# A change to a kernel

A Trainium2 kernel in raw Bass. Each change is traced through the code before it is run; then its result is given, and at the end why.

## The inputs

From the reference program:

~~~python
D_MODEL = 1024
BATCH = 1
SEQ = 256
DEPTH = 2
N_MIXERS = 3
GDN_DK = 128
GDN_DV = 128
GDN_HEADS = D_MODEL // GDN_DK
GDN_CONV = 4
GDN_CHUNK = 64
GDN_QK = GDN_HEADS * GDN_DK
GDN_V = GDN_HEADS * GDN_DV
GDN_IN = 2 * GDN_QK + 2 * GDN_V + 2 * GDN_HEADS
MOBA_DH = 128
MOBA_HEADS = D_MODEL // MOBA_DH
MOBA_BLOCK = 256
MOBA_TOPK = 3
MOBA_QBLOCK = 16
ROPE_THETA = 500000.0
ROPE_DIMS = MOBA_DH // 4
RET_DK = 256
RET_DV = 512
RET_HEADS = D_MODEL // RET_DK
RET_CHUNK = 128
XPOS_BASE = 10000.0
D_FF = ((8 * D_MODEL + 3 * 256 - 1) // (3 * 256)) * 256
DEEPNORM_ALPHA = (2 * DEPTH) ** 0.25
DEEPNORM_BETA = (8 * DEPTH) ** -0.25
LN_EPS = 1e-5
NORM_EPS = 1e-6
NEG_INF = -1e30
F32 = jnp.float32
DEPTH_2 = 1
GRID_W = 64
CTX_LEN = 256
FF_HALF = 2816
F_GROUPS = 4
F_GROUP_DIM = 128
F_WIDTH = F_GROUPS * F_GROUP_DIM
M_HEADS = 4
M_HEAD_DIM = 256
M_WIDTH = M_HEADS * M_HEAD_DIM
CONV_K = 3
CHUNK = 128
N_ADA = 9
EPS = 1e-6
COL_F = 0
COL_Q = COL_F + F_WIDTH
def setup_inputs(seed=0):
    out = dict(first_inputs(seed))
    for name, value in second_inputs(seed + 1).items():
        if name != "x":
            out[name + "_2"] = value
    return out
def setup_inputs(seed=0):
    import zlib
    import numpy as np
    out = dict(_drawn_inputs(seed))
    spreads = {}
    factors = {'a_norm_g': 21.558, 'conv_b_2': 40.029, 'head_g_2': 4.151}
    for name, (base, spread) in spreads.items():
        noise = np.random.default_rng([zlib.crc32(name.encode()), seed]).standard_normal(out[name].shape)
        drawn = base * np.exp(spread * noise) if base else spread * noise
        out[name] = jnp.asarray(drawn.astype(out[name].dtype))
    for name, factor in factors.items():
        out[name] = (out[name] * factor).astype(out[name].dtype)
    return out
~~~

## The kernel

This version passes the check below. Parts that the changes do not touch are left out, as marked.

~~~python
from contextlib import ExitStack
import numpy as np
import concourse.bass as bass
from concourse import mybir
F32 = mybir.dt.float32
F32R = mybir.dt.float32r
ALU = mybir.AluOpType
ACT = mybir.ActivationFunctionType
AX = mybir.AxisListType.X
P = 128
T = 256
TT = T // P
D = 1024
KD = D // P
FF = 2816
KF = FF // P
# ... lines 17 to 19 left out
CC = 256
CHUNK = KD * CC
RING = 3
G_HEADS = 8
G_CHUNK = 64
M_HEADS = 4
MD = 256
# ... lines 27 to 49 left out
COL_F, COL_Q, COL_K, COL_V, COL_O, COL_GATES = 0, 512, 1536, 2560, 3584, 4608
# ... lines 51 to 84 left out
    for name, (at, width) in TABLES.items():
# ... lines 86 to 91 left out
class Segment:
    def __init__(self, name, n, kind, src, k=KD, evicted=None):
        self.name, self.n, self.kind, self.src, self.k = name, n, kind, src, k
        self.evicted = evicted
        self.cut, self.bank, self.before = [0] * n, [0] * n, 0
def walk(q, body):
    for j in range(q.n):
        body(j, q.cut[j], q.bank[j])
def wait_from(eng, sem, value):
    if not isinstance(value, int) or value > 0:
        eng.wait_ge(sem, value)
def build(nc, A, out):
# ... lines 104 to 110 left out
    ah = sb("ah", [P, KD, T], F32R)
    al = sb("al", [P, KD, T], F32R)
    x0 = sb("x0", [P, TT, D])
    x1 = sb("x1", [P, TT, D])
    gb = sb("gb", [P, 2, D])
# ... lines 116 to 123 left out
    def at(name, kb, shape, dt=F32):
        size = int(np.prod(shape[1:])) * 4
        assert kb * 1024 + size <= ARENA * 1024, name
        return nc.alloc_sbuf_tensor_at(name, shape, dt, offset=base + int(kb * 1024))
# ... lines 128 to 132 left out
    xn = at("xn", 66, [P, TT, D])
    tadd = at("tadd", 74, [P, 2, 512])
    ps = [ctx.enter_context(nc.psum_tensor(f"ps{n}", [P, 512], F32)) for n in range(8)]
    def bank(n, a):
        return ps[n][:, :].rearrange("p (a b) -> p a b", a=a)
# ... lines 138 to 144 left out
    def S(name, value=None):
        old, ended = TAKES_OVER.get(name, (name, 0))
        if old not in sems:
            sems[old] = ctx.enter_context(nc.semaphore(old))
        return sems[old] if value is None else (sems[old], value + ended)
    def columns(w, off=0):
        v = w.rearrange("(k p) n -> p k n", p=P)
        def src(j, slot):
            dst = raw[:, slot, :].rearrange("p (k n) -> p k n", k=KD)
# ... lines 154 to 156 left out
    def gate_up(w):
        v = w.rearrange("(k p) n -> p k n", p=P)
        def src(j, slot):
            dst = raw[:, slot, :].rearrange("p (k h n) -> p k h n", k=KD, h=2)
            for h in range(2):
                yield dst[:, :, h, :], v[:, :, bass.ds(j * P + h * FF, P)]
        return src
    def rows(w):
        v = w.rearrange("(k p) n -> p k n", p=P)
        def src(j, slot):
            dst = raw[:, slot, :].rearrange("p (k n) -> p k n", k=2)
            for h in range(2):
                yield dst[:, h:h + 1, :], v[:, bass.ds(j * 2 + h, 1), :]
        return src
    def columns4(w):
        v = w.rearrange("(k p) n -> p k n", p=P)
        def src(j, slot):
            dst = raw[:, slot, 0:4 * CC].rearrange("p (k n) -> p k n", k=4)
# ... lines 175 to 177 left out
    def ada_columns(w):
        v = w.rearrange("(k p) n -> p k n", p=P)
        def src(j, slot):
            dst = raw[:, slot, :].rearrange("p (k n) -> p k n", k=2)
# ... lines 182 to 185 left out
    w_in = A["w_in_2"][0]
    segs = {}
    order = [
# ... lines 189 to 191 left out
        Segment("up0", KF, "B", gate_up(A["f_w13"][0]), evicted="hid"),
        Segment("down0", KF // 2, "W2", rows(A["f_w2"][0])),
        Segment("m_qkv", 12, "A", columns(A["b_w_qkv"][0]), evicted="taken_a"),
        Segment("m_out", 4, "A", columns(A["b_w_out"][0]), evicted="taken_d"),
        Segment("up1", KF, "B", gate_up(A["f_w13"][1]), evicted="hid"),
# ... lines 197 to 206 stand in the diff
        Segment("l_f", 2, "B", columns(w_in, COL_F), evicted="taken_a"),
        Segment("l_o", 4, "B", columns(w_in, COL_O), evicted="taken_a"),
        Segment("l_br", 8, "B", columns(w_in, COL_BR), evicted="taken_a"),
        Segment("four", 4, "B", columns4(A["w_four_2"][0]), k=4, evicted="taken_d"),
        Segment("mproj", 4, "B", columns(A["w_mproj_2"][0]), evicted="taken_d"),
# ... lines 212 to 216 left out
        segs[q.name] = q
# ... lines 218 to 221 left out
        q.cut[j] = c
# ... lines 223 to 238 left out
    def used(name, j):
        return S("used", segs[name].cut[j] + 1)
    def load_stream(sp):
        for r, (q, j) in enumerate(LOADS):
# ... lines 243 to 248 left out
            for dst, src in q.src(j, r % RING):
                sp.dma_start(dst, src).then_inc(S(f"landed{r % RING}"), 16)
    def cut_hi(act, c):
# ... lines 252 to 254 left out
        wait_from(act, *S("used", c - RING + 1))
        act.copy(whi[:, c % RING, :], raw[:, r % RING, :]).then_inc(S("hi_ready"), 1)
    def cut_lo(dve, c):
# ... lines 258 to 260 left out
        dve.tensor_tensor(wlo[:, c % RING, :], raw[:, r % RING, :], whi[:, c % RING, :].bitcast(F32),
                          ALU.subtract).then_inc(S("lo_ready"), 1)
    def cut_ahead(eng, c):
        if c + RING < len(CUTS):
            if eng is nc.scalar:
                cut_hi(eng, c + RING)
            else:
                cut_lo(eng, c + RING)
# ... lines 269 to 274 left out
    def products(pe, out_ap, pairs):
        last = None
        n = len(pairs)
# ... lines 278 to 284 stand in the diff
            slot = c % RING
            if q.kind == "W2":
                w = [p[:, slot, :].rearrange("p (k n) -> p k n", k=2) for p in (whi, wlo)]
                for kk in range(2):
                    k = 2 * j + kk
                    for tt in range(TT):
                        cols_ = slice(tt * P, tt * P + P)
                        for h in range(2):
                            n = slice(512 * h, 512 * h + 512)
                            for i, (x, y) in enumerate([(xh, w[0]), (xh, w[1]), (xl, w[0])]):
                                last = pe.matmul(ps[4 + 2 * tt + h][:, :], x[:, k, cols_], y[:, kk, n],
# ... lines 296 to 301 stand in the diff
            wl = wlo[:, slot, 0:q.k * CC].rearrange("p (k n) -> p k n", k=q.k)
            for f in range(2):
                pairs = []
                for k in range(q.k):
                    cols_ = slice(f * P, f * P + P)
                    if q.kind == "B":
                        pairs += [(wh[:, k, cols_], xh[:, k, :]), (wh[:, k, cols_], xl[:, k, :]),
                                  (wl[:, k, cols_], xh[:, k, :])]
                    else:
                        pairs += [(xh[:, k, cols_], wh[:, k, :]), (xh[:, k, cols_], wl[:, k, :]),
# ... lines 312 to 317 stand in the diff
    half_neg = sm(32)
    a_log, dt_bias = sm(8), sm(8)
    gate_bias = sm(16)
    two = lambda v, n: v.rearrange("(r c) -> r c", c=P)[0:n]
    b_in = A["b_in_2"][0]
# ... lines 323 to 348 left out
    def load_params(act):
        act.dma_start(table[:, :], A["table"]).then_inc(S("tables_in"), 16)
        act.dma_start(x0[:, :, :], A["x"][0].rearrange("(t p) d -> p t d", p=P)).then_inc(S("x_in"), 16)
# ... lines 352 to 355 left out
        act.dma_start(a_log, A["a_a_log"].broadcast_to([P, 8])).then_inc(S("params_in"), 16)
        act.dma_start(dt_bias, A["a_dt_bias"].broadcast_to([P, 8])).then_inc(S("params_in"), 16)
# ... lines 358 to 362 left out
    def params_pe(pe):
        pe.wait_ge(*S("tables_in", 16))
        pe.wait_ge(*S("params_in", 16 * N_PARAM_DMA))
        for g in range(4):
            n = GROUP_ROWS[g]
            last = pe.transpose(ps[3][:, g * P:g * P + n], prow[0:n, g, :], ident[0:n, 0:n])
        last.then_inc(S("cols_ps"), 1)
    def params_act(act):
        act.wait_ge(*S("cols_ps", 1))
        for g in range(4):
# ... lines 373 to 379 stand in the diff
                pe.wait_ge(*S("rows_ready", 2 * (n - 1) + tt + 1))
# ... lines 381 to 387 stand in the diff
        tt, kh = b // 2, b % 2
        return buf[:, 4 * kh:4 * kh + 4, tt * P:tt * P + P]
    def turn_act(act, n, last_of=None):
        for b in range(4):
            if n:
                act.wait_ge(*S("shifted", 4 * (n - 1) + b + 1))
                src = tadd[:, b % 2, :].rearrange("p (a b) -> p a b", a=4)
            else:
                act.wait_ge(*S("turned", b + 1))
                src = bank(4 + b, 4)
            if last_of:
                act.wait_ge(*used(last_of, segs[last_of].n - 1))
            act.copy(feat(ah, b), src).then_inc(S("act_hi"), 1)
    def turn_dve(dve, n, scale=None):
        def lo(b):
            dve.wait_ge(*S("act_hi", 4 * n + b + 1))
            src = tadd[:, b % 2, :].rearrange("p (a b) -> p a b", a=4) if n else bank(4 + b, 4)
            dve.tensor_tensor(feat(al, b), src, feat(ah, b).bitcast(F32), ALU.subtract)\
               .then_inc(S("act_lo"), 1)
        for b in range(4):
            if n:
                if b >= 2:
                    lo(b - 2)
                dve.wait_ge(*S("turned", 4 * n + b + 1))
# ... lines 412 to 418 stand in the diff
            lo(2)
            lo(3)
    def turn_pool(pool, n, shift):
        for b in range(4):
            pool.wait_ge(*S("scaled", 4 * (n - 1) + b + 1))
            v = tadd[:, b % 2, :].rearrange("p (a b) -> p a b", a=4)
            pool.tensor_tensor(v, v, shift(4 * (b % 2)).unsqueeze(2).to_broadcast([P, 4, P]),
                               ALU.add).then_inc(S("shifted"), 1)
# ... lines 427 to 429 left out
    def ln_sums_of_banks(dve, n, q):
        dve.wait_ge(*used(q.name, q.n - 1))
        dve.wait_ge(*S("ln_done", 2 * n))
        for tt in range(TT):
            for h in range(2):
# ... lines 435 to 438 left out
                dve.bn_stats(bn[:, tt, h, :], x0[:, tt, c]).then_inc(S("ln_stats"), 1)
# ... lines 440 to 442 left out
    def ln_sums_of_chunks(dve, n, q):
        for j in range(q.n):
            c = q.cut[j]
            cc = slice(CC * j, CC * j + CC)
            dve.wait_ge(*S("used", c + 1))
            wait_from(dve, *S("ln_done", 2 * n))
# ... lines 449 to 451 left out
            for tt in range(TT):
                dve.bn_stats(bn[:, tt, j, :], x0[:, tt, cc]).then_inc(S("lnc_stats"), 1)
# ... lines 454 to 475 left out
    def ln_affine_pool(pool, n, sem, count):
        for tt in range(TT):
# ... lines 478 to 482 left out
            pool.tensor_tensor(x0[:, tt, :], x0[:, tt, :], gb[:, 1, :], ALU.add)\
                .then_inc(S("ln_done"), 1)
    def ln_rows_load(act, n, g, b):
        if n:
            act.wait_ge(*S("ln_done", 2 * n))
        else:
            act.wait_ge(*S("ada_cols", ADA_PARTS))
        act.dma_start(gb[:, 0, :], g.broadcast_to([P, D])).then_inc(S("gb_in"), 16)
        act.dma_start(gb[:, 1, :], b.broadcast_to([P, D])).then_inc(S("gb_in"), 16)
    fh = at("fh", 0, [P, KF, T], F32R)
# ... lines 493 to 529 stand in the diff
            dve.tensor_tensor(f_act[:, j % RING, :], ps[b][:, T:2 * T], f_sig[:, j % RING, :], ALU.mult)\
               .then_inc(S("hid"), 1)
# ... lines 532 to 541 stand in the diff
    conv_y = at("conv_y", 61, [P, RING, 2 * T])
# ... lines 543 to 571 left out
    def over(mask):
        return mask.unsqueeze(1).to_broadcast([P, HG, P])
    def per_head(c):
        return c.unsqueeze(2).to_broadcast([P, HG, P])
    def small_weight_load(act, n, w, off):
        act.dma_start(g_raw[:, :, :], w.rearrange("(k p) n -> p k n", p=P)[:, :, off:off + 16])\
           .then_inc(S("gates_in"), 16)
    def small_weight_cut(dve, n):
        dve.wait_ge(*S("gates_in", 16 * (n + 1)))
        dve.tensor_copy(swh[:, :, :], g_raw[:, :, :]).then_inc(S("gates_cut"), 1)
# ... lines 582 to 589 stand in the diff
            for k in range(KD):
                pairs += [(ah[:, k, c], swh[:, k, :]), (ah[:, k, c], swl[:, k, :]),
                          (al[:, k, c], swh[:, k, :])]
            last = products(pe, ps[out_bank][:, 16 * tt:16 * tt + 16], pairs)
        last.then_inc(S("gates_ps"), 1)
    def gdn_in_pe(pe):
        pe.wait_ge(*S("act_lo", 4))
# ... lines 597 to 599 left out
    def gdn_in_act(act):
# ... lines 601 to 606 left out
        def body(j, c, b):
            act.wait_ge(*S("used", c + 1))
# ... lines 609 to 618 left out
        def body_z(j, c, b):
            act.wait_ge(*S("used", c + 1))
# ... lines 621 to 1057 left out
    def att_in_act(act):
        q = segs["m_qkv"]
        def body(j, c, b):
            act.wait_ge(*S("used", c + 1))
            if j >= 8:
                dst = a_v[:, :, CC * (j - 8):CC * (j - 8) + CC]
            else:
                dst = a_qk[:, :, bass.ds(j * CC, CC)]
# ... lines 1066 to 1128 left out
    def att_act(act):
# ... lines 1130 to 1134 left out
        def out_parts(h):
            act.wait_ge(*S("att_o", h + 1))
            wait_from(act, *S("o_lo", h - 1))
            act.copy(a_o[:, h % 2, :], ps[h % 2][:, 0:T]).then_inc(S("o_copy"), 1)
            act.wait_ge(*S("o_copy", h + 1))
            act.copy(ah[:, h, :], a_o[:, h % 2, :]).then_inc(S("o_hi"), 1)
        for h in range(8):
# ... lines 1142 to 1148 left out
            act.copy(a_pt[:, h % 2, :], ps[6 + h % 2][:, 0:384]).then_inc(S("pt"), 1)
# ... lines 1150 to 1224 left out
    def ada_row_act(act, part):
        act.wait_ge(*S("ada_used", 4 * part + 4))
        wait_from(act, *S("ada_cols", part - 1))
        act.copy(ada_row[:, part % 2, :], ada_bank(part)[:, 0:256]).then_inc(S("ada_row"), 1)
    def ada_sum_dve(dve, part):
        dve.wait_ge(*S("ada_cols", part + 1))
        dst = ada[:, 8 * part:8 * part + 8, :].rearrange("p (i f) w -> p f i w", f=2)
# ... lines 1232 to 1235 left out
    def mods_dve(dve):
        dve.wait_ge(*S("ada", ADA_PARTS))
        for i, (w, scale, _, g) in enumerate(MODS):
            dve.scalar_tensor_tensor(mod_g[:, i, :], ada[:, 8 * scale:8 * scale + 8, w], 1.0,
                                     col("norm_g", 8 * g, 8), ALU.add, ALU.mult).then_inc(S("mods"), 1)
# ... lines 1241 to 1246 stand in the diff
            .then_inc(S("ctx_in"), 16)
    def mod_scale(i):
        return lambda k: mod_g[:, i, k:k + 4]
# ... lines 1250 to 1279 stand in the diff
        act.wait_ge(*used(q.name, q.n - 1))
        for tt in range(TT):
            for h in range(2):
                act.activation(xn[:, tt, 512 * h:512 * h + 512], y(tt, h), ACT.Square,
                               accum_out=res_ss[:, tt, h:h + 1]).then_inc(S("res_sq"), 1)
    def res_pool(pool, n, x, w):
# ... lines 1286 to 1288 left out
        pool.tensor_scalar(res_rn, res_rn, 1.0 / D, EPS, ALU.mult, ALU.add).then_inc(S("res_a"), 1)
        pool.wait_ge(*S("res_a", 2 * n + 2))
        pool.tensor_tensor(res_rn, res_rn, half_neg[:, 0:2], ALU.pow).then_inc(S("res_rn"), 1)
        for tt in range(TT):
            pool.wait_ge(*S("res_scaled", 4 * n + 2 * tt + 2))
            pool.tensor_tensor(x[:, tt, :], x[:, tt, :], xn[:, tt, :], ALU.add).then_inc(S("res"), 1)
    def res_dve(dve, n, y):
        dve.wait_ge(*S("res_rn", n + 1))
        dve.wait_ge(*S("gate_row", 2 * n + 2))
        for tt in range(TT):
            for h in range(2):
                dve.scalar_tensor_tensor(xn[:, tt, 512 * h:512 * h + 512], y(tt, h),
# ... lines 1301 to 1306 stand in the diff
               .then_inc(S("rms_sq"), 1)
    def rms_pool(pool, n):
        for tt in range(TT):
            c = rms_ss[:, tt:tt + 1]
            pool.wait_ge(*S("rms_sq", 2 * n + tt + 1))
            pool.tensor_scalar(c, c, 1.0 / D, EPS, ALU.mult, ALU.add).then_inc(S("rms_mean"), 1)
            pool.wait_ge(*S("rms_mean", 2 * n + tt + 1))
            pool.tensor_tensor(c, c, half_neg[:, 0:1], ALU.pow).then_inc(S("rms_rn"), 1)
    def rms_dve(dve, n, x):
        for tt in range(TT):
            dve.wait_ge(*S("rms_rn", 2 * n + tt + 1))
            dve.tensor_scalar(xn[:, tt, :], x[:, tt, :], rms_ss[:, tt:tt + 1], None, ALU.mult)\
               .then_inc(S("rows_ready"), 1)
    def ffn_banks(tt, h):
        return ps[4 + 2 * tt + h][:, :]
    NH, W1 = M_HEADS, MD + 1
    kt = at("kt", 0, [P, KD, T])
    k_tok = at("k_tok", 8, [P, TT, D])
    v_aug = at("v_aug", 16, [P, TT, NH, W1])
# ... lines 1326 to 1339 stand in the diff
    m_state = sm(6).rearrange("p (d n) -> p d n", d=2)
    m_nlast, m_dec = (sm(4).rearrange("p (d n) -> p d n", d=2) for _ in range(2))
# ... lines 1342 to 1344 left out
    m_decb = m_cols[:, 64:80].rearrange("p (d n h) -> p d n h", d=2, n=2)
    m_den = sm(4)
# ... lines 1347 to 1353 stand in the diff
            slot = j % RING
            act.activation(dst[:, 2 * j:2 * j + 2, :].rearrange("p a t -> p (a t)"),
                           tap_y[:, slot, :], ACT.Silu).then_inc(S("conv3"), 1)
        for j in range(q.n):
            c = q.cut[j]
            slot, b = j % RING, q.bank[j]
            act.wait_ge(*S("used", c + 1))
            wait_from(act, *S("taps3", 6 * (4 * n + j - RING) + 6))
            for f in range(2):
                act.activation(tap_x[:, slot, T * f:T * f + T], ps[b][:, T * f:T * f + T],
                               ACT.Identity, bias=col("b_in", IN_COL[name] + 2 * j + f))\
                   .then_inc(S("tap_in" if f == 0 else "taken_a"), 1)
# ... lines 1366 to 1373 stand in the diff
            slot, i0 = j % RING, 6 * (4 * n + j)
            dve.wait_ge(*evicted(name, j))
            dve.wait_ge(*S("tap_in", 4 * n + j + 1))
            wait_from(dve, *S("conv3", 4 * n + j - RING + 1))
            k = TAP_COL[name] + 2 * j
            x = [tap_x[:, slot, T * f:T * f + T] for f in range(2)]
            y = [tap_y[:, slot, T * f:T * f + T] for f in range(2)]
            for f in range(2):
                dve.tensor_scalar(y[f], x[f], col("conv_w", 16 + k + f), col("conv_b", k + f),
                                  ALU.mult, ALU.add).then_inc(S("taps3"), 1)
            for f in range(2):
                dve.wait_ge(*S("taps3", i0 + f + 1))
                dve.scalar_tensor_tensor(y[f][:, 1:T], x[f][:, 0:T - 1], col("conv_w", k + f),
                                         y[f][:, 1:T], ALU.mult, ALU.add).then_inc(S("taps3"), 1)
            for f in range(2):
                dve.wait_ge(*S("taps3", i0 + f + 3))
# ... lines 1390 to 1395 stand in the diff
        for j in range(q.n):
            c = q.cut[j]
            dve.wait_ge(*S("used", c + 1))
            dve.tensor_tensor(v_aug[:, :, j, 0:MD], bank(q.bank[j], 2),
                              gb[:, 1, CC * j:CC * j + CC].unsqueeze(1).to_broadcast([P, TT, CC]),
                              ALU.add).then_inc(S("taken_d"), 1)
            cut_ahead(dve, c)
# ... lines 1403 to 1409 stand in the diff
        f = m_gate[:, :, :, 1, :]
        dve.tensor_scalar(m_mx, f, -1.0, 0.0, ALU.mult, ALU.max).then_inc(S("m_soft"), 1)
# ... lines 1412 to 1421 left out
    def tile_of(d, p):
# ... lines 1423 to 1429 stand in the diff
                pe.matmul(ps[4 + d][0:4, tt * P:tt * P + P], m_gate[:, tt, d, 0, :], ident,
# ... lines 1431 to 1436 left out
    def m_rows_dve(dve, n):
# ... lines 1438 to 1447 left out
        for p in range(2):
# ... lines 1449 to 1458 left out
            for d in range(2):
# ... lines 1460 to 1463 left out
                dve.tensor_tensor(m_state[0:4, d, p + 1:p + 2], last, m_rows[0:4, d, T + at_:T + at_ + 1],
                                  ALU.subtract).then_inc(S("m_next"), 1)
# ... lines 1466 to 1481 left out
        else:
            dve.tensor_copy(m_cols[:, 64:80], ps[6][:, 64:80]).then_inc(S("m_cols0"), 1)
            src = ps[6][:, 0:64].rearrange("p (d t c h) -> p (d t) c h", d=2, t=2, c=4)
            dst = m_cols[:, 0:64].rearrange("p (d t c h) -> p (d t) c h", d=2, t=2, c=4)
            dve.tensor_copy(dst[:, :, 0:2, :], src[:, :, 0:2, :]).then_inc(S("m_cols"), 1)
    def m_rows_act(act, n):
        act.wait_ge(*S("m_ddiff", n + 1))
        act.activation(m_dec[0:4, :, :], m_dec[0:4, :, :], ACT.Exp).then_inc(S("m_dec"), 1)
        for p in range(2):
            for d in range(2):
                at_ = tile_of(d, p) * P
                c = slice(at_, at_ + P)
                act.activation(m_wk[0:4, d, c], m_rows[0:4, d, c], ACT.Exp,
                               bias=m_nlast[0:4, d, p:p + 1]).then_inc(S("m_wk"), 1)
# ... lines 1496 to 1502 left out
    def m_cols_pe(pe, n):
        pe.wait_ge(*S("m_wk", 4 * n + 4))
# ... lines 1505 to 1517 left out
    def k_tok_pe(pe, n):
        for b in range(4):
            tt, kh = b // 2, b % 2
            pe.wait_ge(*S("conv3", 4 if n == 0 else 8))
            wait_from(pe, *S("k_tok", 4 * n + b - 1 if b > 1 else 0))
# ... lines 1523 to 1528 stand in the diff
    def k_tok_act(act, n):
        for b in range(4):
# ... lines 1531 to 1534 left out
            act.mul(k_tok[:, tt, 512 * kh:512 * kh + 512], ps[(3, 7)[b % 2]][:, :], MD ** -0.5)\
               .then_inc(S("k_tok"), 1)
    UPDATES = [(0, d, p, h) for p in range(2) for d in range(2) for h in range(NH)] + \
              [(1, d, 0, h) for d in range(2) for h in range(NH)]
    def update_pe(pe, u):
# ... lines 1540 to 1542 left out
        pe.wait_ge(*evicted(("c_v", "l_v")[n], 3))
        pe.wait_ge(*S("ones_col", 1))
# ... lines 1545 to 1550 left out
        last.then_inc(S("cell_ps"), 1)
    def update_act(act, u):
# ... lines 1553 to 1555 left out
        act.wait_ge(*S("k_tok", 4 * n + 4))
        wait_from(act, *S("cell_ps", u - 1))
        act.activation(kw[u % 2][:, :], k_tok[:, tt, h * MD:h * MD + MD], ACT.Copy,
                       scale=m_col[:, d, tt, 1, h:h + 1]).then_inc(S("kw"), 1)
    def update_dve(dve, u):
        n, d, p, h = UPDATES[u]
        dve.wait_ge(*S("cell_ps", u + 1))
# ... lines 1563 to 1571 left out
    def pass_pe(pe, s):
# ... lines 1573 to 1578 left out
        if s == 0:
            pe.wait_ge(*S("k_tok", 8))
# ... lines 1581 to 1628 left out
    def pass_dve(dve, s):
# ... lines 1630 to 1633 left out
        if s < 2:
            dve.wait_ge(*S("gate_ps", 4))
# ... lines 1636 to 1641 left out
        for h in range(NH):
# ... lines 1643 to 1646 left out
            dve.tensor_tensor(nq, nq, ps[1][:, 0:W1], ALU.add).then_inc(S("num"), 1)
# ... lines 1648 to 1652 left out
            dve.tensor_tensor(den, den, nq[:, MD:W1], ALU.max).then_inc(S("hden"), 1)
# ... lines 1654 to 1678 left out
    hmh, hml = at("hmh", 0, [P, KD, T], F32R), at("hml", 8, [P, KD, T], F32R)
# ... lines 1680 to 1683 left out
    def lat_in_act(act):
        for name, dst, func, b0 in (("l_f", xft, ACT.Identity, ("b_in", 0)),
# ... lines 1686 to 1688 left out
            for j in range(q.n):
                c = q.cut[j]
                act.wait_ge(*S("used", c + 1))
# ... lines 1692 to 1698 left out
    def head_norm_pool(pool):
# ... lines 1700 to 1705 left out
        pool.tensor_scalar(h_rn, h_rn, 1.0 / MD, EPS, ALU.mult, ALU.add).then_inc(S("hmean"), 1)
# ... lines 1707 to 1720 left out
    def merge_pe(pe):
# ... lines 1722 to 1742 left out
        for b in range(4):
            tt, kh = b // 2, b % 2
            pe.wait_ge(*S("hnorm", 1))
            for k in range(4):
                f = 4 * kh + k
                last = pe.transpose(ps[4 + b][:, k * P:k * P + P],
                                    hsum[:, tt, f // 2, (f % 2) * P:(f % 2) * P + P], ident)
            last.then_inc(S("hm_ps"), 1)
# ... lines 1751 to 1757 stand in the diff
        for half in range(2):
            for tt in range(TT):
                act.wait_ge(*S("zf_ps", 2 * half + tt + 1))
                wait_from(act, *S("yf_ps", half))
                act.copy(zf[:, tt, :, :].rearrange("p a b -> p (a b)"), ps[tt][:, :])\
                   .then_inc(S("zf"), 1)
            act.wait_ge(*S("yf_ps", half + 1))
            act.copy(yfh[:, 2 * half:2 * half + 2, :], bank(2, 2)).then_inc(S("yf"), 1)
        for b in range(4):
            act.wait_ge(*S("hm", b + 1))
            act.copy(feat(hmh, b), hm_tmp(b)).then_inc(S("hm_hi"), 1)
        skip_cuts(act, "four")
        q = segs["mproj"]
        for j in range(q.n):
            c = q.cut[j]
            act.wait_ge(*S("y_sum", j + 1))
# ... lines 1774 to 1779 stand in the diff
            act.wait_ge(*S("used", c + 1))
            act.copy(y_mix[:, :, CC * j:CC * j + CC], bank(q.bank[j], 2)).then_inc(S("taken_a"), 1)
            cut_ahead(act, c)
# ... lines 1783 to 1785 left out
    def merge_dve(dve):
# ... lines 1787 to 1807 left out
        for j in range(q.n):
            c = q.cut[j]
            dve.wait_ge(*S("used", c + 1))
# ... lines 1811 to 1814 left out
        for j in range(q.n):
            c = q.cut[j]
            y = sig_b[:, 8 + 2 * j:10 + 2 * j, :]
            dve.wait_ge(*S("used", c + 1))
            dve.tensor_tensor(y, bank(q.bank[j], 2), y, ALU.mult).then_inc(S("taken_d"), 1)
            dve.wait_ge(*evicted("mproj", j))
# ... lines 1821 to 1823 left out
            dve.tensor_tensor(al[:, 2 * j:2 * j + 2, :], y, ah[:, 2 * j:2 * j + 2, :].bitcast(F32),
                              ALU.subtract).then_inc(S("y_lo"), 1)
# ... lines 1826 to 1839 left out
    def _(pe):
# ... lines 1841 to 1850 left out
        pe.wait_ge(*S("act_lo", 8))
        ffn_pe(pe, 0)
        turn_pe(pe, 2, xn)
        att_in_pe(pe)
        att_pe(pe)
        pe.wait_ge(*S("o_lo", 8))
# ... lines 1857 to 1882 stand in the diff
        m_rows_pe(pe, 1)
# ... lines 1884 to 1888 left out
        pe.wait_ge(*S("num", 16))
# ... lines 1890 to 1899 stand in the diff
        small_weight_load(act, 0, A["a_w_in"][0], 4096)
        start_cuts(act)
        params_act(act)
        turn_act(act, 0)
# ... lines 1904 to 1913 left out
        turn_act(act, 2, "up0")
        att_in_act(act)
        att_act(act)
# ... lines 1917 to 1947 stand in the diff
        conv_act(act, "l_q", qt)
# ... lines 1949 to 1953 left out
        act.dma_start(tokt[:, :, :, :].rearrange("p a b c -> p (a b c)"), A["tok"])\
# ... lines 1955 to 1966 stand in the diff
            act.dma_start(out[tt * P:tt * P + P, :], x0[:, tt, :]).then_inc(S("out_done"), 16)
        act.wait_ge(*S("out_done", 32))
    @block.vector
    def _(dve):
# ... lines 1971 to 1984 left out
        turn_dve(dve, 2, scale_of("ln2_g", 0))
        att_in_dve(dve)
        att_dve(dve)
# ... lines 1988 to 2015 stand in the diff
        conv_dve(dve, "l_q")
# ... lines 2017 to 2029 left out
    def _(pool):
# ... lines 2031 to 2041 left out
        turn_pool(pool, 2, scale_of("ln2_b", 0))
        ln_affine_pool(pool, 1, "rows_ready", 2)
# ... lines 2044 to 2065 stand in the diff
        gate_rows_pool(pool, 2)
        res_pool(pool, 2, x0, 0)
        rms_pool(pool, 4)
        turn_pool(pool, 8, mod_shift(4))
# ... lines 2070 to 2072 left out
def kernel(**inputs):
# ... lines 2074 to 2079 left out
    A = {name: nc.dram_tensor("in_" + name, v.shape, F32, kind="ExternalInput").ap()
# ... lines 2081 to 2085 left out
~~~

## The check

Each version is built for the chip and then run in the instruction-level simulator with its race detector on. The run must end, and the outputs must be finite and agree with the reference within bounds. A version can fail by a data race, a semaphore race, a deadlock, NaN or inf, wrong values, a read of memory that it has not written, or a refusal by the build. The simulator fills memory that was never written with NaN and refuses most reads of bytes that still belong to an earlier tile. The race detector takes semaphore waits and drains, with what follows from them, as order. Queue order serves between TensorE's matmuls and transposes, except in the row-tile case below; on another engine it does not order a compute instruction's write after an earlier compute instruction's read, whatever the distance. It also counts as data races, when nothing orders them, two engines on one PSUM bank and 32-partition quadrant, reads included; two matmuls from different row tiles of one tiling mode into one bank and quadrant; and two Pool instructions in which different Q7 cores both read or both write the same 16 partitions, the cores being counted from each operand's start partition. A wait on an engine's compute instruction covers its earlier compute instructions. Most reads of SBUF or PSUM bytes last written under another tensor's name are refused, padding included.

## Change 1, to the kernel above

~~~diff
--- before.py
+++ after.py
@@ -197,10 +197,10 @@
         Segment("down1", KF // 2, "W2", rows(A["f_w2"][1])),
         Segment("up2", KF, "B", gate_up(A["w13_a_2"][0]), evicted="hid"),
         Segment("down2", KF // 2, "W2", rows(A["w2_a_2"][0])),
+        Segment("up3", KF, "B", gate_up(A["w13_a_2"][0]), evicted="hid"),
+        Segment("down3", KF // 2, "W2", rows(A["w2_a_2"][0])),
         Segment("c_k", 4, "B", columns(w_in, COL_K), evicted="taken_a"),
         Segment("c_v", 4, "A", columns(w_in, COL_V), evicted="taken_d"),
-        Segment("up3", KF, "B", gate_up(A["w13_a_2"][0]), evicted="hid"),
-        Segment("down3", KF // 2, "W2", rows(A["w2_a_2"][0])),
         Segment("l_k", 4, "B", columns(w_in, COL_K), evicted="taken_a"),
         Segment("l_v", 4, "A", columns(w_in, COL_V), evicted="taken_d"),
         Segment("l_q", 4, "B", columns(w_in, COL_Q), evicted="taken_a"),
@@ -278,7 +278,7 @@
         for i, (a, b) in enumerate(pairs):
             last = pe.matmul(out_ap, a, b, start=(i == 0), stop=(i == n - 1))
         return last
-    def stream_pe(pe, name, xh, xl):
+    def stream_pe(pe, name, xh, xl, more=lambda j: None):
         q = segs[name]
         def body(j, c, b):
             pe.wait_ge(*S("lo_ready", c + 1))
@@ -296,6 +296,7 @@
                                                  start=(k == 0 and i == 0),
                                                  stop=(k == KF - 1 and i == 2))
                 last.then_inc(S("used"), 1)
+                more(j)
                 return
             bank_free(pe, q, j)
             wh = whi[:, slot, 0:q.k * CC].rearrange("p (k n) -> p k n", k=q.k)
@@ -312,6 +313,7 @@
                                   (xl[:, k, cols_], wh[:, k, :])]
                 last = products(pe, ps[b][:, f * CC:f * CC + CC], pairs)
             last.then_inc(S("used"), 1)
+            more(j)
         walk(q, body)
     ident, ones = tab("ident"), tab("ones")
     eps_col = sm(1)
@@ -373,7 +375,9 @@
             n = GROUP_ROWS[g]
             last = act.copy(cols[:, g, 0:n], ps[3][:, g * P:g * P + n])
             last.then_inc(S("cols_ready"), 1)
+    TURN_BANK = (4, 4, 4, 4, 0, 0, 0, 4, 4)
     def turn_pe(pe, n, src):
+        bank0 = TURN_BANK[n]
         for b in range(4):
             tt, kh = b // 2, b % 2
             if n:
@@ -381,7 +385,7 @@
             else:
                 pe.wait_ge(*S("x_in", 16))
             for k in range(4):
-                last = pe.transpose(ps[4 + b][:, k * P:k * P + P],
+                last = pe.transpose(ps[bank0 + b][:, k * P:k * P + P],
                                     src[:, tt, (4 * kh + k) * P:(4 * kh + k + 1) * P], ident)
             last.then_inc(S("turned"), 1)
     def feat(buf, b):
@@ -412,7 +416,7 @@
                 dve.wait_ge(*S("act_lo", 4 * n + b - 1 if b >= 2 else 4 * n))
                 g = scale(4 * (b % 2)).unsqueeze(2).to_broadcast([P, 4, P])
                 dve.tensor_tensor(tadd[:, b % 2, :].rearrange("p (a b) -> p a b", a=4),
-                                  bank(4 + b, 4), g, ALU.mult).then_inc(S("scaled"), 1)
+                                  bank(TURN_BANK[n] + b, 4), g, ALU.mult).then_inc(S("scaled"), 1)
             else:
                 lo(b)
         if n:
@@ -493,37 +497,45 @@
     fl = at("fl", 22, [P, KF, T], F32R)
     f_sig = at("f_sig", 44, [P, RING, T])
     f_act = at("f_act", 74, [P, RING, T])
-    def ffn_pe(pe, n, gate=None):
-        stream_pe(pe, f"up{n}", ah, al)
-        if gate is not None:
-            gate_rows_pe(pe, gate)
+    UP_AT, DOWN_AT, GATE_AT = 5, 3, (9, 13)
+    def ffn_pe(pe, n, gate=None, down_turn=None):
+        def up_more(j):
+            if gate is not None and j in GATE_AT:
+                gate_rows_pe(pe, gate, GATE_AT.index(j))
+        def down_more(j):
+            if down_turn and j == DOWN_AT:
+                turn_pe(pe, down_turn, xn)
+        stream_pe(pe, f"up{n}", ah, al, up_more)
         pe.wait_ge(*S("hid_lo", KF * (n + 1)))
-        stream_pe(pe, f"down{n}", fh, fl)
-    def ffn_act(act, n, gate=None):
+        stream_pe(pe, f"down{n}", fh, fl, down_more)
+    def ffn_act(act, n, gate=None, up_work=None, down_work=None):
         q = segs[f"up{n}"]
         def hi(j):
             act.wait_ge(*S("hid", j + (KF * n + 1)))
-            act.copy(fh[:, j, :], f_act[:, j % RING, :])\
-               .then_inc(S("hid_hi"), 1)
+            act.copy(fh[:, j, :], f_act[:, j % RING, :]).then_inc(S("hid_hi"), 1)
         def body(j, c, b):
             act.wait_ge(*S("used", c + 1))
             act.activation(f_sig[:, j % RING, :], ps[b][:, 0:T], ACT.Silu).then_inc(S("silu"), 1)
             if j:
                 hi(j - 1)
             cut_ahead(act, c)
+            if gate is not None and j in GATE_AT:
+                gate_rows_act(act, gate, GATE_AT.index(j))
+            if up_work and j == UP_AT:
+                up_work(act)
         walk(q, body)
         hi(KF - 1)
-        if gate is not None:
-            gate_rows_act(act, gate)
-        q = segs[f"down{n}"]
-        walk(q, lambda j, c, b: cut_ahead(act, c))
-    def ffn_dve(dve, n):
+        def down(j, c, b):
+            cut_ahead(act, c)
+            if down_work and j == DOWN_AT:
+                down_work(act)
+        walk(segs[f"down{n}"], down)
+    def ffn_dve(dve, n, up_work=None, down_work=None):
         q = segs[f"up{n}"]
         def lo(j):
             dve.wait_ge(*S("hid_hi", j + (KF * n + 1)))
-            row = fh[:, j, :]
             dve.tensor_tensor(fl[:, j, :], f_act[:, j % RING, :],
-                              row.bitcast(F32), ALU.subtract).then_inc(S("hid_lo"), 1)
+                              fh[:, j, :].bitcast(F32), ALU.subtract).then_inc(S("hid_lo"), 1)
         def body(j, c, b):
             dve.wait_ge(*S("silu", j + (KF * n + 1)))
             wait_from(dve, *S("hid_lo", j + (KF * n - RING + 1)))
@@ -532,10 +544,15 @@
             if j:
                 lo(j - 1)
             cut_ahead(dve, c)
+            if up_work and j == UP_AT:
+                up_work(dve)
         walk(q, body)
         lo(KF - 1)
-        q = segs[f"down{n}"]
-        walk(q, lambda j, c, b: cut_ahead(dve, c))
+        def down(j, c, b):
+            cut_ahead(dve, c)
+            if down_work and j == DOWN_AT:
+                down_work(dve)
+        walk(segs[f"down{n}"], down)
     HG = 4
     qkv = at("qkv", 0, [P, 24, T])
     gz = at("gz", 24, [P, 8, T])
@@ -582,8 +599,12 @@
         dve.wait_ge(*S("gates_cut", 2 * n + 1))
         dve.tensor_tensor(swl[:, :, :], g_raw[:, :, :], swh[:, :, :].bitcast(F32), ALU.subtract)\
            .then_inc(S("gates_cut"), 1)
-    def gates_pe(pe, n, out_bank, free_sem=None, free=0):
+    def gates_pe(pe, n, out_bank):
         pe.wait_ge(*S("gates_cut", min(2 * n + 2, 4)))
+        if n == 1:
+            pe.wait_ge(*S("gate_row", 4))
+        if n == 2:
+            pe.wait_ge(*S("k_tok", 4))
         for tt in range(TT):
             pairs = []
             c = slice(tt * P, tt * P + P)
@@ -1241,6 +1262,9 @@
         for i, (w, gate, g, factor) in enumerate(GATES):
             dve.scalar_tensor_tensor(gate_c[:, i, :], ada[:, 8 * gate:8 * gate + 8, w], factor,
                                      col("norm_g", 8 * g, 8), ALU.mult, ALU.mult).then_inc(S("mods"), 1)
+    def ones_pool(pool):
+        pool.wait_ge(*used("down3", segs["down3"].n - 1))
+        pool.memset(v_aug[:, :, :, MD:W1], 1.0).then_inc(S("ones_col"), 1)
     def ctx_load(pool):
         pool.wait_ge(*S("st", 8))
         pool.dma_start(x1[:, :, :], A["ctx_2"][0].rearrange("(t p) d -> p t d", p=P))\
@@ -1250,30 +1274,32 @@
     def mod_shift(i):
         w, _, shift, _ = MODS[i]
         return lambda k: ada[:, 8 * shift + k:8 * shift + k + 4, w]
+    g_diag = at("g_diag", 53, [P, D])
+    def gate_diag(n, h):
+        buf = g_diag[:, :] if n < 2 else xn[:, 0, :]
+        return buf[:, 512 * h:512 * h + 512]
     def gate_rows_pool(pool, n):
         pool.wait_ge(*S("mods", 9))
-        pool.wait_ge(*S("act_lo", 4 * (n_turns(n) + 1)))
         if n == 2:
             pool.wait_ge(*S("hm_lo", 4))
+        if n == 3:
+            pool.wait_ge(*S("act_lo", 36))
         for h in range(2):
-            pool.tensor_tensor(xn[:, 0, 512 * h:512 * h + 512].rearrange("p (a b) -> p a b", a=4), over(ident),
+            wait_from(pool, *S("gate_ps", 2 * n))
+            pool.tensor_tensor(gate_diag(n, h).rearrange("p (a b) -> p a b", a=4), over(ident),
                                per_head(gate_c[:, n, 4 * h:4 * h + 4]), ALU.mult)\
                 .then_inc(S("gate_diag"), 1)
-    def n_turns(n):
-        return (4, 6, 7, 8)[n]
-    def gate_rows_pe(pe, n):
-        for h in range(2):
-            pe.wait_ge(*S("gate_diag", 2 * n + h + 1))
-            wait_from(pe, *S("gate_row", 2 * n + h))
-            pe.matmul(ps[3][:, :], ones, xn[:, 0, 512 * h:512 * h + 512], start=True, stop=True)\
-                .then_inc(S("gate_ps"), 1)
-    def gate_rows_act(act, n):
-        for h in range(2):
-            act.wait_ge(*S("gate_ps", 2 * n + h + 1))
-            if n == 0:
-                act.wait_ge(*S("ln_done", 8))
-            wait_from(act, *S("res_scaled", 4 * n))
-            act.copy(gb[:, 0, 512 * h:512 * h + 512], ps[3][:, :]).then_inc(S("gate_row"), 1)
+    def gate_rows_pe(pe, n, h):
+        pe.wait_ge(*S("gate_diag", 2 * n + h + 1))
+        wait_from(pe, *S("gate_row", 2 * n + h))
+        pe.matmul(ps[3][:, :], ones, gate_diag(n, h), start=True, stop=True)\
+            .then_inc(S("gate_ps"), 1)
+    def gate_rows_act(act, n, h):
+        act.wait_ge(*S("gate_ps", 2 * n + h + 1))
+        if n == 0:
+            act.wait_ge(*S("ln_done", 8))
+        wait_from(act, *S("res_scaled", 4 * n))
+        act.copy(gb[:, 0, 512 * h:512 * h + 512], ps[3][:, :]).then_inc(S("gate_row"), 1)
     res_ss = sm(4).rearrange("p (t h) -> p t h", t=2)
     res_rn, rms_ss = sm(2), sm(2)
     def res_act(act, n, y, q):
@@ -1301,6 +1327,9 @@
                                          res_rn[:, tt:tt + 1], gb[:, 0, 512 * h:512 * h + 512],
                                          ALU.mult, ALU.mult).then_inc(S("res_scaled"), 1)
     def rms_act(act, n, x, sem, count, step=1):
+        if n == 0:
+            act.wait_ge(*S("ln_done", 6))
+            act.wait_ge(*S("turned", 16))
         for tt in range(TT):
             act.wait_ge(*S(sem, count + step * tt))
             act.activation(xn[:, tt, :], x[:, tt, :], ACT.Square, accum_out=rms_ss[:, tt:tt + 1])\
@@ -1326,14 +1355,14 @@
     qt = at("qt", 25.125, [P, KD, T])
     hsum = at("hsum", 33.125, [P, TT, NH, MD])
     tap_x = at("tap_x", 41.125, [P, RING, 2 * T])
-    tap_y = at("tap_y", 67, [P, RING, 2 * T])
+    tap_y = at("tap_y", 33.125, [P, RING, 2 * T])
     kw = [at(f"kw{i}", (24.0625, 65.375)[i], [P, MD]) for i in range(2)]
     cell = at("cell", 47.125, [P, 2, NH, 2, W1])
     m_rows = at("m_rows", 41.125, [P, 2, 512])
     m_cm = at("m_cm", 45.125, [P, 2, 256])
     m_a = at("m_a", 67, [P, 2, 256])
     m_em = at("m_em", 69, [P, 2, 256])
-    m_wk = at("m_wk", 71, [P, 2, 256])
+    m_wk = at("m_wk", 39.125, [P, 2, 256])
     m_nq = at("m_nq", 63.25, [P, 2, W1])
     m_gate = sm(32).rearrange("p (t d c h) -> p t d c h", t=2, d=2, c=2)
     m_sp, m_mx = (sm(16).rearrange("p (t d h) -> p t d h", t=2, d=2) for _ in range(2))
@@ -1347,7 +1376,7 @@
     CONVS = {"c_k": 0, "l_k": 1, "l_q": 2}
     IN_COL = {"c_k": 12, "l_k": 12, "l_q": 4}
     TAP_COL = {"c_k": 8, "l_k": 8, "l_q": 0}
-    def conv_act(act, name, dst):
+    def conv_act(act, name, dst, more=lambda j: None):
         q, n = segs[name], CONVS[name]
         def silu(j):
             act.wait_ge(*S("taps3", 6 * (4 * n + j) + 6))
@@ -1366,8 +1395,9 @@
             if j:
                 silu(j - 1)
             cut_ahead(act, c)
+            more(j)
         silu(q.n - 1)
-    def conv_dve(dve, name):
+    def conv_dve(dve, name, more=lambda j: None):
         q, n = segs[name], CONVS[name]
         for j in range(q.n):
             c = q.cut[j]
@@ -1390,6 +1420,7 @@
                 dve.scalar_tensor_tensor(y[f][:, 0:T - 1], x[f][:, 1:T], col("conv_w", 32 + k + f),
                                          y[f][:, 0:T - 1], ALU.mult, ALU.add).then_inc(S("taps3"), 1)
             cut_ahead(dve, c)
+            more(j)
     def values_dve(dve, name):
         q = segs[name]
         dve.wait_ge(*S("vrow_in", 16))
@@ -1403,7 +1434,7 @@
     def m_gates_dve(dve, n):
         dve.wait_ge(*S("gates_ps", n + 2))
         flat_g = m_gate.rearrange("p t d c h -> p t (d c h)")
-        dve.tensor_tensor(flat_g, ps[7][:, 0:32].rearrange("p (t c) -> p t c", t=2),
+        dve.tensor_tensor(flat_g, ps[3][:, 0:32].rearrange("p (t c) -> p t c", t=2),
                           gate_bias.unsqueeze(1).to_broadcast([P, 2, 16]), ALU.add)\
            .then_inc(S("m_gate"), 1)
         dve.wait_ge(*S("m_gate", n + 1))
@@ -1423,7 +1454,7 @@
         return p if d == 0 else 1 - p
     def m_rows_pe(pe, n):
         pe.wait_ge(*S("m_soft", 4 * n + 4))
-        pe.wait_ge(*S("act_lo", 4 * (6 + 2 * n)))
+        pe.wait_ge(*S("scaled", 4 * 7))
         for d in range(2):
             u = tab("uf" if d == 0 else "ub")
             for tt in range(TT):
@@ -1523,6 +1554,8 @@
             dst = ps[(3, 7)[b % 2]]
             if b < 2:
                 pe.wait_ge(*S("m_gate", n + 1))
+            if n == 0 and b == 1:
+                pe.wait_ge(*S("scaled", 4 * 7))
             for k in range(4):
                 last = pe.transpose(dst[:, k * P:k * P + P], kt[:, 4 * kh + k, tt * P:tt * P + P], ident)
             last.then_inc(S("k_tok_ps"), 1)
@@ -1751,7 +1784,7 @@
         pe.wait_ge(*S("yf_lo", 2))
         stream_pe(pe, "four", yfh, yfl)
         pe.wait_ge(*S("hm_lo", 4))
-        stream_pe(pe, "mproj", hmh, hml)
+        stream_pe(pe, "mproj", hmh, hml, lambda j: gate_rows_pe(pe, 2, j - 2) if j >= 2 else None)
         pe.wait_ge(*S("y_lo", 4))
         stream_pe(pe, "w_out", ah, al)
     def merge_act(act):
@@ -1774,6 +1807,8 @@
             act.copy(ah[:, 2 * j:2 * j + 2, :], sig_b[:, 8 + 2 * j:10 + 2 * j, :])\
                .then_inc(S("y_hi"), 1)
             cut_ahead(act, c)
+            if j >= 2:
+                gate_rows_act(act, 2, j - 2)
         q = segs["w_out"]
         for j in range(q.n):
             c = q.cut[j]
@@ -1857,26 +1892,24 @@
         stream_pe(pe, "m_out", ah, al)
         turn_pe(pe, 3, xn)
         pe.wait_ge(*S("act_lo", 16))
-        ffn_pe(pe, 1)
-        turn_pe(pe, 4, xn)
+        ffn_pe(pe, 1, down_turn=4)
         pe.wait_ge(*S("act_lo", 20))
-        ffn_pe(pe, 2, 0)
-        turn_pe(pe, 5, xn)
+        ffn_pe(pe, 2, gate=0, down_turn=5)
         pe.wait_ge(*S("act_lo", 24))
-        gates_pe(pe, 1, 7)
+        ffn_pe(pe, 3, gate=1, down_turn=6)
+        pe.wait_ge(*S("act_lo", 28))
+        gates_pe(pe, 1, 3)
         stream_pe(pe, "c_k", ah, al)
         stream_pe(pe, "c_v", ah, al)
+        pe.wait_ge(*S("res_scaled", 8))
+        turn_pe(pe, 7, xn)
         k_tok_pe(pe, 0)
         m_rows_pe(pe, 0)
         m_cols_pe(pe, 0)
         for u in range(16):
             update_pe(pe, u)
-        turn_pe(pe, 6, xn)
-        pe.wait_ge(*S("act_lo", 28))
-        ffn_pe(pe, 3, 1)
-        turn_pe(pe, 7, xn)
         pe.wait_ge(*S("act_lo", 32))
-        gates_pe(pe, 2, 7)
+        gates_pe(pe, 2, 3)
         for name in ("l_k", "l_v", "l_q"):
             stream_pe(pe, name, ah, al)
         k_tok_pe(pe, 1)
@@ -1890,10 +1923,9 @@
         for name in ("l_f", "l_o", "l_br"):
             stream_pe(pe, name, ah, al)
         merge_pe(pe)
-        gate_rows_pe(pe, 2)
         turn_pe(pe, 8, xn)
         pe.wait_ge(*S("act_lo", 36))
-        ffn_pe(pe, 4, 3)
+        ffn_pe(pe, 4, gate=3)
     @block.scalar
     def _(act):
         load_params(act)
@@ -1917,31 +1949,27 @@
         ln_rows_load(act, 2, A["ln1_g"][1:2], A["ln1_b"][1:2])
         skip_cuts(act, "m_out")
         turn_act(act, 3, "m_out")
-        ffn_act(act, 1)
+        ffn_act(act, 1, up_work=lambda e: rms_act(e, 0, x1, "ctx_in", 16, 0),
+                down_work=lambda e: turn_act(e, 4, "up1"))
         ln_rows_load(act, 3, A["ln2_g"][1:2], A["ln2_b"][1:2])
-        act.wait_ge(*S("ln_done", 8))
-        act.dma_start(gb[:, 1, :], A["b_in_2"][:, COL_V:COL_V + D].broadcast_to([P, D]))\
-           .then_inc(S("vrow_in"), 16)
-        small_weight_load(act, 1, w_in, COL_GATES)
-        rms_act(act, 0, x1, "ctx_in", 16, 0)
-        turn_act(act, 4, "up1")
-        ffn_act(act, 2, 0)
+        def second_rows(e):
+            rms_act(e, 1, x0, "ln_done", 7)
+            e.dma_start(gb[:, 1, :], A["b_in_2"][:, COL_V:COL_V + D].broadcast_to([P, D]))\
+             .then_inc(S("vrow_in"), 16)
+            small_weight_load(e, 1, w_in, COL_GATES)
+        ffn_act(act, 2, gate=0, up_work=second_rows, down_work=lambda e: turn_act(e, 5, "up2"))
         res_act(act, 0, ffn_banks, segs["down2"])
-        rms_act(act, 1, x1, "res", 1)
-        turn_act(act, 5, "up2")
+        ffn_act(act, 3, gate=1, up_work=lambda e: rms_act(e, 2, x1, "res", 1),
+                down_work=lambda e: turn_act(e, 6, "up3"))
+        res_act(act, 1, ffn_banks, segs["down3"])
         m_gates_act(act, 0)
-        conv_act(act, "c_k", kt)
+        conv_act(act, "c_k", kt, lambda j: rms_act(act, 3, x0, "res", 3) if j == 2 else None)
         skip_cuts(act, "c_v")
+        turn_act(act, 7, "c_v")
         k_tok_act(act, 0)
         m_rows_act(act, 0)
         for u in range(16):
             update_act(act, u)
-        rms_act(act, 2, x0, "cell_ps", 16, 0)
-        turn_act(act, 6, "c_v")
-        ffn_act(act, 3, 1)
-        res_act(act, 1, ffn_banks, segs["down3"])
-        rms_act(act, 3, x0, "res", 3)
-        turn_act(act, 7, "up3")
         m_gates_act(act, 1)
         conv_act(act, "l_k", kt)
         skip_cuts(act, "l_v")
@@ -1955,12 +1983,11 @@
            .then_inc(S("tok_in"), 16)
         lat_in_act(act)
         merge_act(act)
-        gate_rows_act(act, 2)
         act.wait_ge(*evicted("w_out", 3))
         res_act(act, 2, mix_rows, segs["w_out"])
         rms_act(act, 4, x0, "res", 5)
         turn_act(act, 8, "w_out")
-        ffn_act(act, 4, 3)
+        ffn_act(act, 4, gate=3)
         res_act(act, 3, ffn_banks, segs["down4"])
         for tt in range(TT):
             act.wait_ge(*S("res", 7 + tt))
@@ -1988,28 +2015,23 @@
         ln_sums_of_chunks(dve, 2, segs["m_out"])
         ln_rows(dve, 2)
         turn_dve(dve, 3, scale_of("ln1_g", 8))
-        ffn_dve(dve, 1)
+        ffn_dve(dve, 1, up_work=lambda e: rms_dve(e, 0, x1), down_work=lambda e: turn_dve(e, 4, mod_scale(0)))
         ln_sums_of_banks(dve, 3, segs["down1"])
         ln_rows(dve, 3, "ln_last")
-        small_weight_cut(dve, 1)
-        rms_dve(dve, 0, x1)
-        turn_dve(dve, 4, mod_scale(0))
-        ffn_dve(dve, 2)
+        def second_rows_dve(e):
+            rms_dve(e, 1, x0)
+            small_weight_cut(e, 1)
+        ffn_dve(dve, 2, up_work=second_rows_dve, down_work=lambda e: turn_dve(e, 5, mod_scale(2)))
         res_dve(dve, 0, ffn_banks)
-        rms_dve(dve, 1, x1)
-        turn_dve(dve, 5, mod_scale(1))
+        ffn_dve(dve, 3, up_work=lambda e: rms_dve(e, 2, x1), down_work=lambda e: turn_dve(e, 6, mod_scale(1)))
         m_gates_dve(dve, 0)
-        conv_dve(dve, "c_k")
+        res_dve(dve, 1, ffn_banks)
+        conv_dve(dve, "c_k", lambda j: rms_dve(dve, 3, x0) if j == 2 else None)
         values_dve(dve, "c_v")
+        turn_dve(dve, 7, mod_scale(3))
         m_rows_dve(dve, 0)
         for u in range(16):
             update_dve(dve, u)
-        rms_dve(dve, 2, x0)
-        turn_dve(dve, 6, mod_scale(2))
-        ffn_dve(dve, 3)
-        res_dve(dve, 1, ffn_banks)
-        rms_dve(dve, 3, x0)
-        turn_dve(dve, 7, mod_scale(3))
         m_gates_dve(dve, 1)
         conv_dve(dve, "l_k")
         values_dve(dve, "l_v")
@@ -2044,22 +2066,21 @@
         ln_pool(pool, 2)
         turn_pool(pool, 3, scale_of("ln1_b", 8))
         ln_affine_pool(pool, 2, "rows_ready", 4)
+        rms_pool(pool, 0)
+        turn_pool(pool, 4, mod_shift(0))
         ln_pool(pool, 3)
         ln_affine_pool(pool, 3, "ln_last", 0)
-        rms_pool(pool, 0)
-        turn_pool(pool, 4, mod_shift(0))
         gate_rows_pool(pool, 0)
+        rms_pool(pool, 1)
+        turn_pool(pool, 5, mod_shift(2))
         res_pool(pool, 0, x1, 0)
-        rms_pool(pool, 1)
-        turn_pool(pool, 5, mod_shift(1))
-        pool.memset(v_aug[:, :, :, MD:W1], 1.0).then_inc(S("ones_col"), 1)
+        gate_rows_pool(pool, 1)
         rms_pool(pool, 2)
-        turn_pool(pool, 6, mod_shift(2))
-        gate_rows_pool(pool, 1)
+        turn_pool(pool, 6, mod_shift(1))
         res_pool(pool, 1, x0, 0)
         rms_pool(pool, 3)
+        ones_pool(pool)
         turn_pool(pool, 7, mod_shift(3))
-        pool.memset(v_aug[:, :, :, MD:W1], 1.0).then_inc(S("ones_col"), 1)
         for s in range(4):
             pass_pool(pool, s)
         head_norm_pool(pool)
~~~

### Trace

1. Hunks in order.
- `order`: `up3`/`down3` move ahead of `c_k`/`c_v`.
- `stream_pe` gains `more(j)` after each `used` increment.
- `TURN_BANK`: turns 4, 5 and 6 use banks 0-3, the others 4-7; the read in `turn_dve` follows it.
- `ffn_pe/act/dve`: gate rows at up j=9 and 13, other work at up j=5 and down j=3.
- `gates_pe`: waits `gate_row` 4 and `k_tok` 4; bank 7 becomes 3, also in `m_gates_dve`.
- `ones_pool`: one memset behind `down3`.
- `g_diag` at 53 KiB for gates 0 and 1; gate functions go per half.
- `rms_act`: two waits at n=0.
- `tap_y` goes from 67 to 33.125, `m_wk` from 71 to 39.125.
- `conv_*` gain `more`; `m_rows_pe` and `k_tok_pe` wait `scaled` 28.
- Gate 2 moves into `mproj`; the PE, ACT, DVE and Pool bodies are reordered.

2. Does each input still meet its modulation? rms 0 takes x1 into turn 4 with mod 0. rms 1 takes x0 into turn 5 with `mod_scale(2)`/`mod_shift(2)`. rms 2 takes x1 after `res` 1 into turn 6 with mod 1. rms 3 takes x0 after `res` 3 into turn 7 with mod 3. `up2` then reads x1, `up3` x0, `c_k` the context, `l_k` x0. Gates 0 and 1 and `res_pool` targets x1, x0 match. The values agree.

3. Counts. `turn_pe` waits `rows_ready` 2*(n-1)+tt+1. Turns 1 to 3 end at 6, and `ln_rows(dve, 3, "ln_last")` names another semaphore, so rms 0 gives 7 and 8 for turn 4. Turn 7 ends `scaled` at 24+4=28 and `act_lo` at 32. Both new constants are right.

4. Turn 4 inside `down1`: do banks 0-3 collide? `down` accumulates in `ps[4 + 2 * tt + h]`, banks 4-7. PE passed `hid_lo` KF*(n+1) first, so every up chunk has been consumed. `up2` starts after `act_lo` 20, by which time all of turn 4's banks have been read. For turns 5 and 6 bank 3 last held a gate row, read by ACT at up j=13; `hid_lo` 22 of that FFN follows `hid_hi`, later on ACT. Closed. Where the chunks' own banks are assigned is left out.

5. ah/al in turn 4: `turn_act(e, 4, "up1")` waits for the last `used` of `up1`, and `lo` waits `act_hi`. tadd, 74-78 KiB, overlaps f_act, 74-77. The first tadd write waits `turned`, from PE after `hid_lo`; `hid_lo` covers DVE's reads, and `hid_hi` ACT's. f_act's next write follows `act_lo`, `used` and `silu`. Closed.

6. xn, 66-74 KiB, in up1 j=5: rms 0 writes squares. `turned` 16 ends turn 3's reads, `ln_done` 6 the affine of LN 2. In up2, rms 1 waits `ln_done` 7 and 8, which follow DVE's LN 3, itself behind `used` of the last `down1` chunk and therefore behind turn 4 on PE. In up3, rms 2 waits `res` 1 and 2, so Pool has read the rows. `res_act` waits the last down chunk, after turn 5 or 6. Every owner change has a wait.

7. Banks 4-7 between FFNs: can `down2` overwrite `down1` before LN 3 reads it? `ln_sums_of_banks(3)` stands before `ffn_dve(2)`, and `down2` waits `hid_lo` 66, later on DVE. `down3` follows `res_dve(0)` the same way, and that waits `res_rn`, after ACT's squares. Turn 7 has `res_scaled` 8. Closed.

8. Deadlock. Up2 j=5: ACT waits `ln_done`, which needs DVE's LN 3 (queued earlier), the gb DMA and Pool, none behind ACT's later work. Pool reaches `gate_rows_pool(0)` after `ln_affine_pool(3)` without needing PE's up2, so j=9 is fed. Then `rms_pool` 1 serves DVE j=5, and `turn_pool` 5 serves down2 j=3. Up3 j=5: `res` 1 needs `res_dve(0)`, before `ffn_dve(3)`. In c_k, `res_dve(1)` precedes `conv_dve`; at j=2 ACT issues `tap_in` before `more`, and DVE's j=1 taps are ahead. No cycle appears.

9. g_diag occupies 53-57 KiB, inside cell (47.125 to about 63.19), clear of fh, fl, f_sig, xn and f_act. Pool writes it; PE reads after `gate_diag`. For n=1 `gate_ps` 2 ends the old reads. cell comes only in the updates, after `gate_ps` 4 on PE.

10. Bank 3: `gates_pe` 1 waits `gate_row` 4 and comes after `act_lo` 28, ending the gate row and turn 6. k_tok's first block waits `m_gate` 1. Bank 7 at b=1 waits `scaled` 28. `gates_pe` 2 waits `k_tok` 4. Banks 4 and 5 in `m_rows_pe` wait `scaled` 28. The update banks are left out; `k_tok_pe(1)` waits `m_gate` 2, after the first 16 updates' reads on DVE.

11. tap_y is 6 KiB, 33.125-39.125, after qt's end at 33.125; m_wk is 39.125-41.125, ending where tap_x begins. Both overlie fl, but their writers follow c_k's `used`, after `down3`. hsum, 33.125-41.125, is written in the passes, after q's conv and the column transposes; the pass waits are left out.

12. With no FFN between updates and l_k, does tap_x overwrite live m_rows? ACT's tap_x write waits `used` of l_k; PE reached it after updates that needed `kw`, which needs the columns, after m_rows. Closed. The single memset suffices: `values_dve` writes only 0:MD, and `ones_pool` waits the last `down3` read of bytes 16-24 KiB. The printed update wait is `ones_col` 1.

13. vrow's DMA into `gb[:, 1, :]` follows rms 1's `ln_done` 8. The small weights load and cut both lie in up2 j=5, in semaphore order; g_raw's address is left out.

14. Gate 2 in `mproj`: `gate_diag` 5 needs Pool after `hm_lo` 4, which PE has itself passed. Half 1 waits `gate_row` 5, issued by ACT at j=2. res 2 overwrites xn after `w_out`. Gate 3 waits `act_lo` 36. Closed.

15. Forecast: no fault on the printed lines. The riskiest new access is turn 6's write of bank 3 inside `down3`, closed by `pe.wait_ge(*S("hid_lo", KF * (n + 1)))`. What remains is the left-out update banks ahead of l_k, and `TAKES_OVER`; a race would be the likeliest failure.

Verdict before the run: it passes the check (chance of passing: 73 in 100).

### Result

The version passed the check. It also gave the right result on a Trainium2 chip.

## Why change 1 passed

A near version deadlocked:

~~~text
DeadlockException: Deadlock detected!
simulate(): machine quiescent with 18 timeline(s) still parked — deadlock:
  core 0 I-15209: parked on SemWait { wait: SyncWait { sync_type: semaphore, id: 113, ant_name: Some("used"), wait_mode: sem_ge_imm, wait_value: Some(144), wait_reg: None }, receive_overhead_ns: 8 }
  core 0 I-17551: parked on SemWait { wait: SyncWait { sync_type: semaphore, id: 217, ant_name: Some("silu"), wait_mode: sem_ge_imm, wait_value: Some(67), wait_reg: None }, receive_overhead_ns: 11 }
[cut]
~~~

From that version to this one:

~~~diff
--- before.py
+++ after.py
@@ -198,8 +198,8 @@
         Segment("up2", KF, "B", gate_up(A["w13_a_2"][0]), evicted="hid"),
         Segment("down2", KF // 2, "W2", rows(A["w2_a_2"][0])),
+        Segment("up3", KF, "B", gate_up(A["w13_a_2"][0]), evicted="hid"),
+        Segment("down3", KF // 2, "W2", rows(A["w2_a_2"][0])),
         Segment("c_k", 4, "B", columns(w_in, COL_K), evicted="taken_a"),
         Segment("c_v", 4, "A", columns(w_in, COL_V), evicted="taken_d"),
-        Segment("up3", KF, "B", gate_up(A["w13_a_2"][0]), evicted="hid"),
-        Segment("down3", KF // 2, "W2", rows(A["w2_a_2"][0])),
         Segment("l_k", 4, "B", columns(w_in, COL_K), evicted="taken_a"),
         Segment("l_v", 4, "A", columns(w_in, COL_V), evicted="taken_d"),
~~~

The easiest place to break was cut numbering. `q.cut[j] = c` numbers weight chunks by position in `order`. PE waits `lo_ready` c+1, ACT waits `used` c+1, and `cut_ahead` prepares only cut c+RING. These absolute counts require PE, ACT and DVE to consume segments in `order`'s sequence.

The change runs `ffn_pe(pe, 3, gate=1, down_turn=6)` before `c_k`. The moved `Segment("up3", ...)` and `Segment("down3", ...)` lines keep the list in step.

The near version left `c_k` and `c_v` ahead of them. Its message fits: `silu` 67 = 22·3+1 is DVE at chunk 0 of `up3`. `used` 144 is then likely ACT at that chunk, c = 143. With the eight chunks of `c_k` and `c_v` unconsumed, `used` stands at 135, and the last `cut_ahead`, at cut 134, reaches cut 137, so `lo_ready` reaches 138. PE would need 144; its wait is not in the cut message. Moved, `up3` starts at 135, already cut. The left-out segments were not counted directly; 135 follows from 144. The rule comes from the code.

The trace in hindsight. The forecast was right. The real hazard went untested: step 1 notes that `up3`/`down3` "move ahead of" `c_k`/`c_v`, but no step compares that order with the engine bodies. Step 8 checked stalls between ACT, DVE, Pool and PE and found "No cycle appears", which is true, yet it omitted `lo_ready` and `cut_ahead`. Its other reasons hold: `scaled` 28, `act_lo` 32, `hid_lo` 66, `res_scaled` 8, `gate_diag` 5 and the 53-57 KiB `g_diag` recount correctly. Steps 4, 10, 11 and 13 leaned on left-out lines for chunk banks, update banks, pass waits and g_raw's address. The pass settles the doubts about update banks and `TAKES_OVER` for this run.

To carry over. When segments that share one running cut counter are reordered, compare the list that numbers them with the consumption order on PE, ACT and DVE, and check that `cut_ahead` has reached the first chunk of each segment.
